# A change to a kernel

A Trainium2 kernel in raw Bass. Each change is traced through the code before it is run; then its result is given, and at the end why.

## The inputs

From the reference program:

~~~python
D_MODEL = 1024
BATCH = 1
SEQ = 1024
DEPTH = 2
DEC_BATCH = 1
DEC_SEQ = 32
PAST_LEN = 2048
CHUNK = 64
N_MIXERS = 2
N_A = (DEPTH + 1) // 2
N_B = DEPTH // 2
CONV_W = 3
CONV_HIST = CONV_W - 1
POOL_WINDOWS = (2, 4, 8, 16)
N_POOL_GROUPS = len(POOL_WINDOWS)
POOL_GROUP = D_MODEL // N_POOL_GROUPS
POOL_HIST = max(POOL_WINDOWS) - 1
D_FF = 4 * D_MODEL
D_PLE = 256
ALPHA = (2 * DEPTH) ** 0.25
BETA = (8 * DEPTH) ** -0.25
LN_EPS = 1e-5
kernel_name = "hybrid_shortconv_pool_streaming_step"
_drawn_inputs = setup_inputs
def setup_inputs(seed: int = 0) -> dict:
    key = jax.random.key(seed)
    ks = jax.random.split(key, 20)
    f32 = jnp.float32
    n = lambda k, shape, s: jax.random.normal(k, shape, f32) * s
    return {
        "x_prompt": n(ks[0], (BATCH, SEQ, D_MODEL), 1.0),
        "x_sample": n(ks[1], (DEC_BATCH, DEC_SEQ, D_MODEL), 1.0),
        "state_conv": n(ks[2], (N_A, DEC_BATCH, CONV_HIST, D_MODEL), 1.0),
        "state_pool": n(ks[3], (N_B, DEC_BATCH, POOL_HIST, D_MODEL), 1.0),
        "p_prompt": n(ks[4], (DEPTH, BATCH, SEQ, D_PLE), 1.0),
        "p_sample": n(ks[5], (DEPTH, DEC_BATCH, DEC_SEQ, D_PLE), 1.0),
        "a_w_in": n(ks[6], (N_A, D_MODEL, 3 * D_MODEL), D_MODEL ** -0.5),
        "a_conv_w": n(ks[7], (N_A, CONV_W, D_MODEL), CONV_W ** -0.5),
        "a_w_out": n(ks[8], (N_A, D_MODEL, D_MODEL), BETA * D_MODEL ** -0.5),
        "b_w_grp": n(ks[9], (N_B, N_POOL_GROUPS, POOL_GROUP, POOL_GROUP), BETA * POOL_GROUP ** -0.5),
        "b_scale": 1.0 + n(ks[10], (N_B, D_MODEL), 0.1),
        "ln1_g": 1.0 + n(ks[11], (DEPTH, D_MODEL), 0.05),
        "ln1_b": n(ks[12], (DEPTH, D_MODEL), 0.02),
        "ln2_g": 1.0 + n(ks[13], (DEPTH, D_MODEL), 0.05),
        "ln2_b": n(ks[14], (DEPTH, D_MODEL), 0.02),
        "mlp_w1": n(ks[15], (DEPTH, D_MODEL, D_FF), D_MODEL ** -0.5),
        "mlp_w2": n(ks[16], (DEPTH, D_FF, D_MODEL), BETA * D_FF ** -0.5),
        "ple_w": n(ks[17], (DEPTH, D_PLE, D_MODEL), BETA * D_PLE ** -0.5),
        "ple_gate_w": n(ks[18], (DEPTH, D_MODEL, D_MODEL), D_MODEL ** -0.5),
    }
def setup_inputs(seed=0):
    import zlib
    import numpy as np
    out = dict(_drawn_inputs(seed))
    spreads = {}
    factors = {}
    for name, (base, spread) in spreads.items():
        noise = np.random.default_rng([zlib.crc32(name.encode()), seed]).standard_normal(out[name].shape)
        drawn = base * np.exp(spread * noise) if base else spread * noise
        out[name] = __import__('jax').numpy.asarray(drawn.astype(out[name].dtype))
    for name, factor in factors.items():
        out[name] = (out[name] * factor).astype(out[name].dtype)
    return out
~~~

## The kernel

This version passes the check below. Parts that the changes do not touch are left out, as marked.

~~~python
from contextlib import ExitStack
from dataclasses import dataclass, field
import concourse.bass as bass
from concourse import mybir
F32 = mybir.dt.float32
F32R = mybir.dt.float32r
ALU = mybir.AluOpType
ACT = mybir.ActivationFunctionType
P = 128
D = 1024
KD = D // P
PROMPT, SAMPLE = 1024, 32
TOKENS = PROMPT + SAMPLE
NG = 3
TG = TOKENS // NG
TAIL = PROMPT - (NG - 1) * TG
FF = 4 * D
CHUNK = 2
NCH = FF // P // CHUNK
PLE = 256
KP = PLE // P
WINDOWS = (2, 4, 8, 16)
HIST = 15
CH = 2
DEPTH = 2
ALPHA = (2 * DEPTH) ** 0.25
EPS = 1e-5
U = 1024
GCOLS = KD * TG
LEAD = (5, 3), (9, 5)
NORMS = [("mix", 0, 0), ("mix", 0, 1), ("mix", 0, 2),
# ... lines 32 to 38 stand in the diff
    ('mix', 0, 2): (33, 34, 35, 35, 36, 36, 36, 37, 40, 40, 41, 41, 43, 44, 45, 51, 59, 60, 60, 61, 61, 64, 64, 64, 72),
    ('mlp', 0, 0): (181, 181, 181, 183, 184, 185, 185, 185, 185, 186, 187, 187, 188, 188, 189, 189, 192, 193, 193, 193, 193, 193, 193, 193, 194, 196, 196, 196, 197, 199, 199, 200, 200, 202, 202, 203, 204),
    ('mix', 1, 0): (204, 204, 205, 205, 209, 209, 209, 209, 209, 210, 211, 211, 212, 212, 212, 213, 213, 216, 216, 216, 216, 216, 216, 218, 225),
    ('mlp', 0, 1): (225, 225, 227, 227, 228, 228, 229, 230, 230, 232, 232, 232, 234, 238, 240, 240, 241, 241, 241, 241, 241, 243, 243, 243, 245, 248, 248, 248, 252, 253, 253, 257, 257, 257, 257, 258, 259),
    ('mix', 1, 1): (261, 262, 263, 263, 265, 265, 266, 267, 268, 268, 271, 272, 273, 273, 273, 276, 276, 276, 276, 277, 279, 280, 280, 280, 282),
    ('mlp', 0, 2): (282, 282, 284, 284, 287, 287, 287, 287, 289, 289, 290, 290, 291, 292, 292, 293, 294, 294, 295, 297, 297, 297, 297, 297, 297, 298, 300, 300, 300, 300, 301, 301, 302, 302, 303, 304, 305),
    ('mix', 1, 2): (305, 305, 306, 308, 309, 312, 312, 313, 313, 313, 314, 314, 315, 316, 317, 317, 320, 320, 320, 320, 320, 321, 321, 322, 322),
    ('mlp', 1, 0): (357, 357, 358, 359, 361, 362, 364, 365, 365, 366, 367, 370, 374, 380, 380, 380, 384, 384, 387, 395, 403),
    ('mlp', 1, 1): (433, 433, 434, 434, 436, 436, 436, 437, 440, 440, 440, 440, 442, 444, 445, 445, 452, 452, 454, 455, 455),
}
REFILL_LATER = {
    4: 2, 6: 1, 7: 1, 8: 1, 9: 1, 11: 1, 12: 1, 13: 1, 15: 1, 16: 2, 17: 2, 19: 1, 22: 1, 23: 1, 26: 1, 27: 1, 35: 1,
    39: 1, 44: 1, 45: 2, 46: 1, 47: 1, 48: 1, 50: 2, 52: 2, 53: 1, 57: 1, 67: 2, 69: 1, 70: 2, 73: 2, 75: 1, 77: 1, 81:
    1, 89: 1, 93: 1, 101: 1, 109: 1, 113: 1, 117: 1, 121: 1, 125: 1, 127: 1, 131: 1, 140: 2, 143: 1, 144: 2, 146: 1,
    148: 1, 151: 1, 156: 1, 157: 1, 158: 1, 159: 1, 167: 1, 171: 1, 181: 1, 183: 1, 184: 2, 185: 1, 186: 2, 187: 1, 188:
    2, 189: 1, 190: 1, 193: 1, 196: 2, 197: 1, 201: 1, 211: 1, 213: 1, 215: 1, 216: 1, 218: 1, 221: 1, 225: 1, 245: 1,
    253: 1, 261: 1, 263: 1, 267: 1, 275: 1, 280: 1, 281: 1, 283: 2, 285: 2, 287: 1, 288: 1, 290: 1, 291: 2, 295: 1, 296:
    1, 298: 1, 301: 2, 302: 1, 305: 2, 308: 2, 310: 2, 311: 1, 316: 2, 317: 1, 319: 1, 321: 1, 326: 1, 328: 2, 329: 2,
    330: 2, 331: 2, 332: 2, 333: 1, 334: 1, 336: 1, 338: 2, 339: 2, 343: 1, 344: 1, 348: 1, 349: 1, 352: 1, 359: 1, 360:
    1, 365: 1, 370: 1, 371: 1, 373: 1, 374: 1, 375: 1, 376: 1, 377: 2, 378: 2
}
@dataclass
class Unit:
    name: tuple
    row: int
    s: int
    q: int
    use: int
    before: object
@dataclass
class Step:
    kind: str
# ... lines 71 to 73 left out
    blocks: object = None
# ... lines 75 to 111 left out
    for step in plan:
        step.need = [holds[slot] for slot in step.need]
# ... lines 114 to 117 left out
        step.side = [x[:-1] + (holds[x[-1]],) if x[0] == "grp" else x for x in step.side]
    return first
def give_slots(plan, stays):
    freed = sorted(range(len(stays)), key=lambda i: stays[i][2])
    slots = {}
    for i, (name, begin, end) in enumerate(stays):
# ... lines 124 to 137 left out
        for step in plan[begin:end + 1]:
# ... lines 139 to 141 left out
    for step in plan:
        step.slots = [x[1] for x in step.units]
        step.slot = step.slots[0] if step.slots else 0
def make_plan():
    plan = []
# ... lines 147 to 149 left out
    def add(kind, **fields):
# ... lines 151 to 161 left out
    def refill(step, name, slot, conds=()):
        step.refill.append((name, slot, list(conds)))
    def token_inputs(layer, n):
        part = min(range(NG), key=lambda part: r_used.get(part, 0))
        held[n] = part
        users = [step for step in plan if step.kind == "down" and step.part == part]
        last, conds = (users[-1], [("b_full", r_used[part])]) if users else (outputs_done, [("out_added", NG * KD)])
# ... lines 169 to 219 left out
        for v, (_, groups) in enumerate(todo):
# ... lines 221 to 247 left out
    def beside(first, rows, places, grp_from=0):
        tiles[:] = tiles or [s for s in plan if s.kind not in ("ple", "refill")]
        assert len(rows) == len(places) and list(places) == sorted(places), (len(rows), places)
        for parts, place in zip(rows, places):
            assert plan.index(tiles[place]) >= first and (parts[0][0] != "grp" or plan.index(tiles[place]) > grp_from), (parts, place)
            tiles[place].side += parts
        return plan.index(tiles[places[-1]])
# ... lines 255 to 279 left out
    for step in downs[-4:-2]:
        step.before_last = True
    for step in downs[-2:]:
        step.final = True
# ... lines 284 to 294 left out
        at = max(i for i in range(marks["gates", layer, n]) if plan[i].kind == "ple")
        return at, plan[at].b + 1
    def last_down(layer, n):
        at = max(i for i in range(marks["end", layer]) if plan[i].kind == "down" and plan[i].n == n)
        return at, ("b_free", plan[at].b + 4)
    outs_at = [i for i, s in enumerate(plan) if s.kind == "out"]
    at = beside(outs_at[7], norm(("mix", 0, 0), ("out_added", 8)), PLACES["mix", 0, 0])
    assert at < marks["gates", 0, 0] - 2 * KD
    at = beside(max(at, outs_at[19]), norm(("mix", 0, 1), ("out_added", 20)), PLACES["mix", 0, 1])
    assert at < marks["before", 0, 1]
    at = beside(max(at, outs_at[23]), norm(("mix", 0, 2), ("out_added", 24)), PLACES["mix", 0, 2])
    assert at < marks["before", 0, 2]
    grp_loads(*ple_end(0, 2))
    grp_from = ple_end(0, 2)[0] + 3
    at = 0
    for n in range(NG):
        begin, done = last_down(0, n)
        at = beside(max(begin, at), norm(("mlp", 0, n), done) + pooling(n), PLACES["mlp", 0, n], grp_from=grp_from)
        ple_loads(at + 1, 1, [("grp_full", 8 * (n + 1))])
        at = beside(at, norm(("mix", 1, n), ("y_added", 8 * (n + 1))), PLACES["mix", 1, n])
        limit = marks["end", 0] if n == 0 else marks["before", 1, n]
        assert at < limit, (n, at, limit)
# ... lines 317 to 322 stand in the diff
        at = beside(max(begin, at), norm(("mlp", 1, n), done), PLACES["mlp", 1, n])
        assert at < marks["end", 1]
    return plan
def bass_streaming_trunk(nc, x_t, w_stream, p_t, vectors, conv_hist, pool_hist, y_t, conv_new, pool_new):
    plan = make_plan()
    first_units = number_units(plan)
    V_SCALE, V_LN, V_RATIO = 3 * KD, 4 * KD, 4 * KD + 4 * 2 * KD
    NV = V_RATIO + len(WINDOWS) * HIST
    with ExitStack() as ctx:
        cursor = [-(-nc.sbuf_base // 32) * 32]
        def place(name, shape, dt, at=None):
# ... lines 334 to 347 left out
        xh, _ = place("x_hi", big, F32R)
        acc, _ = place("acc", big, F32, at1)
# ... lines 350 to 352 left out
        WIN = HIST + TG + HIST
        w0, at = place("win_0", [P, 2, WIN], F32, at2)
        w1, at = place("win_1", [P, 2, WIN], F32, at)
        w2, at = place("win_2", [P, 2, WIN], F32, at)
        assert at <= at3
        row_hi, at = place("row_mean_hi", [P, 2 * CHUNK, P], F32R, at2)
        row_lo, at = place("row_mean_lo", [P, 2 * CHUNK, P], F32R, at)
        row_sum, at = place("row_sum", [P, 2 * CHUNK], F32, at)
        ident, at = place("identity", [P, P], F32, at)
        diag, at = place("rstd_diagonal", [P, 3, P], F32, at)
        assert at <= at3
        rh, at = place("r_hi", [P, NG * CHUNK * TG], F32R, at3)
        rl, at = place("r_lo", [P, NG * CHUNK * TG], F32R, at)
        tt, at = place("t", [P, 2, TG], F32, at)
        gs, at = place("y_scaled_t", [P, 2, TG], F32, at)
# ... lines 368 to 370 left out
        xraw, _ = place("x_raw", big, F32, at6)
        squares, _ = place("ln_squares", big, F32, at6)
        ws, _ = place("w_split", [P, 6, 2, U], F32R)
        UW = CH + PROMPT + CH + SAMPLE
        CW = TG + CH
        ub, at = place("u", [P, UW], F32, at7 + 4 * 2 * U * 4)
        gcs, at = place("gc", [P, NG, TG], F32, at)
        cv, at = place("conv", [P, NG, CW], F32, at)
        assert at <= at7 + 6 * 2 * U * 4
        raw, _ = place("w_raw", [P, 4, U], F32)
        w3, _ = place("win_3", [P, 2, WIN], F32)
        ones, _ = place("ones", [P, P], F32)
        ones_r, _ = place("ones_r", [P, P], F32R)
        vec, _ = place("vec", [P, NV], F32)
        zeros, _ = place("zeros", [P, 2, HIST], F32)
        chist, _ = place("conv_history", [P, KD * CH], F32)
        phist, _ = place("pool_history", [P, KD, HIST], F32)
        cnew, _ = place("conv_state", [P, KD * 2 * CH], F32)
        tails, _ = place("tails", [P, 2, KD, HIST], F32)
        s_mean, _ = place("sum_mean", [P, TG], F32)
        s_var, at = place("sum_var", [P, TG], F32)
        std, _ = place("std", [P, TG], F32, at - -(-TG * 4 // 32) * 32)
        var, _ = place("var", [P, TG], F32)
        rstd, _ = place("rstd", [P, TG], F32)
        assert cursor[0] <= nc.sbuf_usable_end, (cursor[0], nc.sbuf_usable_end)
        wa, wb = (w0, w1), (w2, w3)
        ps = ctx.enter_context(nc.psum_tensor("ps", [P, 8, 512], F32))
        LN_BANK, B_BANK, GRP_BANK, FIRST_BANK = 2, 3, 7, 3
        X_PIECES, W_PIECES = ((0, 1), (1, 2), (2, 3), (3, 4), (4, 6), (6, 8)), ((0, 1), (1, 2), (2, 3), (3, 4))
# ... lines 400 to 416 left out
        a_full, a_free, b_full, b_free = sem("a_full"), sem("a_free"), sem("b_full"), sem("b_free")
# ... lines 418 to 424 left out
        centred, squared, var_copied, std_done, rstd_done, normed, affine, ln_hi, h_ready, ln_step = (
            sem(n) for n in ("centred", "squared", "var_copied", "std_done", "rstd_done", "normed", "affine", "ln_hi", "h_ready",
                             "ln_step"))
        last_lowered, last_squared, last_normed, last_affine, last_shifted = (
            sem(n) for n in ("last_lowered", "last_squared", "last_normed", "last_affine", "last_shifted"))
        rows_summed, rows_hi, rows_ready = (sem(n) for n in ("rows_summed", "rows_hi", "rows_ready"))
        acc_summed, squares_summed, late_squares, ident_zeroed, ident_ready, diag_done, rstd_full = (
            sem(n) for n in ("acc_summed", "squares_summed", "late_squares", "ident_zeroed", "ident_ready", "diag_done", "rstd_full"))
        last_vars = sem("last_vars")
        downs = [step for step in plan if step.kind == "down"]
        last_down, last_n = downs[-2], downs[-2].n
# ... lines 436 to 439 left out
        VAR_BANKS, RSTD_BANK = (GRP_BANK, 1, LN_BANK), 1
        TOKEN_COLS = [(0, 0, P), (P, 0, P), (TG - P, 3 * P - TG, TG - 2 * P)]
        block = ctx.enter_context(nc.Block())
        def wait(eng, s, value):
            if not isinstance(value, int) or value > 0:
                eng.wait_ge(s, value)
        def blk(t, n, k):
            at = n * GCOLS + k * TG
            return t[:, at:at + TG] if isinstance(at, int) else t[:, bass.ds(at, TG)]
        def grp(t, n):
            return t[:, n * GCOLS:(n + 1) * GCOLS]
        def half(t, n, h):
            return t[:, n * GCOLS + h * GCOLS // 2:n * GCOLS + (h + 1) * GCOLS // 2]
        def sum_part(t, n, j):
            at = n * GCOLS + GCOLS // 2 + j * TG
            return t[:, at:at + TG]
        def x_piece(t, q):
            return t[:, X_PIECES[q][0] * TG:X_PIECES[q][1] * TG]
        def w_piece(t, q):
            return t[:, 0:3, W_PIECES[q][0] * P:W_PIECES[q][1] * P]
        def conv_bank(m, n, j):
            return FIRST_BANK + j if isinstance(m, int) and n == 0 else j
        def grp3(t, n):
            return grp(t, n).rearrange("p (k t) -> p k t", k=KD)
        def f32(ap):
            return ap.bitcast(F32)
        def rpart(t, n, f):
            at = (n * CHUNK + f) * TG
            return t[:, at:at + TG]
        def vcol(at):
# ... lines 470 to 474 left out
        def norm_of(i):
            kind, layer, n = NORMS[i]
            return kind, layer, n, (2 * layer + (kind == "mlp")) * 2 * KD + V_LN
# ... lines 478 to 481 left out
        def subtract_hi(eng, u, slot):
            if isinstance(slot, tuple):
                cols = slice(slot[1] * KP * TG, (slot[1] + 1) * KP * TG)
                ins = eng.tensor_tensor(rl[:, cols], raw[:, u.q, 0:KP * TG], f32(rh[:, cols]), ALU.subtract)
            else:
                ins = eng.tensor_tensor(ws[:, slot, 1, :], raw[:, u.q, :], f32(ws[:, slot, 0, :]), ALU.subtract)
# ... lines 488 to 492 left out
        def _(sp):
# ... lines 494 to 510 left out
            for q in range(2, 4):
                at, end = W_PIECES[q]
# ... lines 513 to 539 left out
            for at, end in ((0, 2), (2, 4), (4, 6), (6, 7), (7, 8)):
# ... lines 541 to 544 left out
                cols = slice(last_n * GCOLS + at * TG, last_n * GCOLS + end * TG)
# ... lines 546 to 549 left out
        def _(pe):
            def triple(out, slot, col, mov_h, mov_l, first, last):
                wh, wl = ws[:, slot, 0, col:col + P], ws[:, slot, 1, col:col + P]
                pe.matmul(out, wh, mov_h, start=first, stop=False)
                pe.matmul(out, wh, mov_l, start=False, stop=False)
                return pe.matmul(out, wl, mov_h, start=False, stop=last)
# ... lines 556 to 559 left out
            def conv_in(m):
                begins = isinstance(m, int)
                if begins:
                    for k in range(KD):
                        banks = [ps[:, FIRST_BANK + j, 0:TG] for j in range(3)]
                        first, last = k == 0, k == KD - 1
                        cols = slice(k * P, (k + 1) * P)
# ... lines 567 to 588 left out
                for n in range(1 if begins else 0, NG):
                    for j, (full, freed) in enumerate(((gc_full, gc_copied), (h_full, u_done), (gb_full, zf_done))):
# ... lines 591 to 594 left out
                        for k in range(KD):
                            if begins and j == 0 and k % (KD // 2) == 0:
                                pe.wait_ge(x_ready, n * 2 + k // (KD // 2) + 5)
                            mm = triple(ps[:, j, 0:TG], j, k * P, blk(xh, n, k), blk(xl, n, k), k == 0, k == KD - 1)
                        mm.then_inc(full, 1)
            def of_parts(n, j):
                pe.matmul(ps[:, LN_BANK, 0:TG], ones_r[:], sum_part(hh, n, j), start=True, stop=False)
                return pe.matmul(ps[:, LN_BANK, 0:TG], ones_r[:], sum_part(hl, n, j), start=False, stop=True)
            def keep_warm(count):
# ... lines 604 to 610 stand in the diff
                pe.wait_ge(r_ready, last_down.r_need)
                for i in range(2 * CHUNK):
                    r = (downs[-4 if i < CHUNK else -2].part, i % CHUNK)
                    pe.matmul(ps[:, LN_BANK, 0:TG], row_hi[:, i, :], rpart(rh, *r), start=False, stop=False)
                    pe.matmul(ps[:, LN_BANK, 0:TG], row_hi[:, i, :], rpart(rl, *r), start=False, stop=False)
                    last = pe.matmul(ps[:, LN_BANK, 0:TG], row_lo[:, i, :], rpart(rh, *r), start=False, stop=i == 2 * CHUNK - 1)
                last.then_inc(mean_full, 1)
# ... lines 618 to 631 stand in the diff
                        last = pe.matmul(ps[:, RSTD_BANK, j * P:j * P + width], ones[:], diag[:, j, skip:P], start=True, stop=True)
                    last.then_inc(rstd_full, 1)
                elif what == "mean":
                    pe.wait_ge(sum_parts, 2 * i + 1)
                    wait(pe, var_copied, i)
                    if NORMS[i][:2] == ("mix", 1):
                        pe.wait_ge(y_scaled, KD * (NORMS[i][2] + 1))
                    of_parts(NORMS[i][2], 0).then_inc(mean_full, 1)
                elif what == "var":
                    pe.wait_ge(sum_parts, 2 * i + 2)
                    pe.wait_ge(centred, 2 * i + 2)
                    of_parts(NORMS[i][2], 1).then_inc(var_full, 1)
                elif what == "grp":
                    n, m = i // KD, i % KD
                    q = m // 2
                    pe.wait_ge(w_lo, rest[0].s + 1)
                    pe.wait_ge(d_ready, n * 4 + q + 1)
                    wait(pe, y_scaled, i - 1)
                    if i % KD == 1:
                        pe.wait_ge(var_copied, NORMS.index(("mlp", 0, n)) + 1)
                    for k in range(2):
                        col = ((q % 2) * 2 + k) * 256 + (m % 2) * P
                        last = triple(ps[:, grp_bank(i), 0:TG], 4 + q // 2, col, blk(hh, n, 2 * q + k), blk(hl, n, 2 * q + k),
                                      k == 0, k == 1)
                    last.then_inc(grp_full, 1)
            def do(step):
# ... lines 658 to 666 left out
                elif step.kind == "gate":
# ... lines 668 to 673 left out
                    full_tile(step.bank, step.slot, hh, hl, step.n).then_inc(a_full, 1)
                elif step.kind == "ple":
                    wait(pe, b_free, step.b - 3)
                    for k in range(KP):
                        last = triple(ps[:, B_BANK + step.bank, 0:TG], 4 + k, step.m * P, rpart(rh, step.part, k), rpart(rl, step.part, k),
                                      k == 0, k == KP - 1)
                    last.then_inc(b_full, 1)
                elif step.kind == "up":
                    pe.wait_ge(a_free, step.a - 1)
                    full_tile(step.bank, step.slot, hh, hl, step.n).then_inc(a_full, 1)
                elif step.kind == "down":
                    if step.b == last_down.b:
                        last_mean()
# ... lines 687 to 696 stand in the diff
            for _ in range(WARM_FIRST):
                pe.matmul(ps[:, GRP_BANK, 0:P], ones[:], ones[:], start=True, stop=True)
            conv_in(0)
            with pe.Fori(1, KD) as m:
                conv_in(m)
# ... lines 702 to 704 left out
        def _(act):
            def split_hi(u, slot, conds=()):
                act.wait_ge(raw_in[u.q], u.use * 16 + 16)
                for name, value in conds:
                    wait(act, sems[name], value)
                if isinstance(slot, tuple):
                    n = slot[1]
                    act.copy(rh[:, n * KP * TG:(n + 1) * KP * TG], raw[:, u.q, 0:KP * TG]).then_inc(w_hi, 1)
                else:
                    act.copy(ws[:, slot, 0, :], raw[:, u.q, :]).then_inc(w_hi, 1)
            def row_sums(i, u):
                wait(act, rows_summed, i)
                act.wait_ge(raw_in[u.q], u.use * 16 + 16)
                act.activation(squares[:, 0:U], raw[:, u.q, :], ACT.Identity, accum_out=row_sum[:, i:i + 1]).then_inc(rows_summed, 1)
# ... lines 719 to 721 left out
            def conv_in(m):
# ... lines 723 to 725 left out
                for n in range(NG):
                    act.wait_ge(gc_full, m * 3 + (n + 1))
                    wait(act, z_ready, m * 3 + (n - 2))
                    act.copy(gcs[:, n, :], ps[:, conv_bank(m, n, 0), 0:TG]).then_inc(gc_copied, 1)
# ... lines 730 to 743 left out
                    act.sem_inc(act_passed, 1)
                    act.copy(blk(hh, n, m), gcs[:, n, :]).then_inc(z_hi_done, 1)
                    if n == NG - 1:
                        split_next(2)
            def side(what, i, *rest):
# ... lines 749 to 756 stand in the diff
                        act.wait_ge(last_normed, k + 1)
                        act.activation(blk(acc, n, k), blk(acc, n, k), ACT.Identity, bias=vcol(at + KD + k),
                                       scale=vcol(at + k)).then_inc(last_affine, 1)
                elif what == "sum_hi":
                    j, = rest
                    act.wait_ge(summed, 2 * i + j + 1)
                    act.copy(sum_part(hh, NORMS[i][2], j), (s_mean, s_var)[j][:]).then_inc(sum_hi_done, 1)
                elif what == "square":
                    n, h = NORMS[i][2], rest[0]
                    act.wait_ge(centred, 2 * i + h + 1)
                    act.activation(half(squares, n, h), half(acc, n, h), ACT.Square).then_inc(squared, 1)
                elif what == "root":
                    act.wait_ge(var_copied, i + 1)
                    wait(act, rstd_done, i)
                    act.activation(std[:], var[:], ACT.Sqrt).then_inc(std_done, 1)
                elif what == "affine":
                    kind, layer, n, at = norm_of(i)
                    q, = rest
                    act.wait_ge(normed, 2 * i + q // 2 + 1)
                    for k in range(2 * q, 2 * q + 2):
                        last = act.activation(blk(acc, n, k), blk(acc, n, k), ACT.Identity, bias=vcol(at + KD + k), scale=vcol(at + k))
                    last.then_inc(affine, 1)
                    if (kind, layer, q) == ("mlp", 0, 3):
                        act.wait_ge(affine, 4 * i + 4)
                        if n < NG - 1:
                            act.copy(tails[:, n, :, :], grp3(acc, n)[:, :, TG - HIST:TG]).then_inc(tail_saved, 1)
# ... lines 783 to 786 left out
                elif what == "hi":
                    kind, layer, n, _ = norm_of(i)
# ... lines 789 to 793 left out
                elif what == "fill":
                    n, q = i // 4, i % 4
                    ks = slice(2 * q, 2 * q + 2)
                    src, dst = grp3(acc, n)[:, ks, :], wa[i % 2]
# ... lines 798 to 868 left out
        def _(dve):
# ... lines 870 to 875 left out
            def conv_in(m):
# ... lines 877 to 881 left out
                for n in range(NG):
# ... lines 883 to 913 left out
                    dve.tensor_tensor(blk(hl, n, m), gcs[:, n, :], f32(blk(hh, n, m)), ALU.subtract).then_inc(z_ready, 1)
# ... lines 915 to 917 left out
            def then(ins):
                steps[0] += 1
                ins.then_inc(ln_step, 1)
                dve.wait_ge(ln_step, steps[0])
            def tree(part, src, tmp, out, done):
                h = GCOLS // 2
                if part == 0:
                    steps[0] += 1
                    dve.tensor_tensor(tmp[:, 0:h], src[:, 0:h], src[:, h:2 * h], ALU.add).then_inc(ln_step, 1)
                else:
                    dve.wait_ge(ln_step, steps[0])
                    then(dve.tensor_tensor(tmp[:, 0:h // 2], tmp[:, 0:h // 2], tmp[:, h // 2:h], ALU.add))
                    dve.tensor_tensor(out, tmp[:, 0:TG], tmp[:, TG:2 * TG], ALU.add).then_inc(done, 1)
            def refine(y, v, out):
                then(dve.scalar_tensor_tensor(out=out, in0=y, scalar=-0.5, in1=y, op0=ALU.mult, op1=ALU.mult))
                then(dve.tensor_tensor(out, out, v, ALU.mult))
                return dve.scalar_tensor_tensor(out=out, in0=out, scalar=1.5, in1=y, op0=ALU.add, op1=ALU.mult)
            def lower(k):
                dve.tensor_tensor(blk(acc, last_n, k), blk(acc, last_n, k), ps[:, LN_BANK, 0:TG],
                                  ALU.subtract).then_inc(last_lowered, 1)
            def over_blocks(ap):
                return ap.rearrange("p (a t) -> p a t", a=1).to_broadcast([P, KD // 2, TG])
            def half3(t, n, h):
# ... lines 941 to 955 stand in the diff
                    dve.wait_ge(rstd_done, i + 1)
                    dve.wait_ge(ident_ready, 1)
                    for j in range(3):
                        dve.tensor_scalar(diag[:, j, :], ident[:], rstd[:, j:j + 1], None, ALU.mult).then_inc(diag_done, 1)
                    dve.wait_ge(rstd_full, 1)
                    for k in range(KD):
                        dve.tensor_tensor(blk(acc, n, k), blk(acc, n, k), ps[:, RSTD_BANK, 0:TG], ALU.mult).then_inc(last_normed, 1)
                    at = norm_of(i)[3]
                    for k in range(KD - 2, KD):
                        dve.wait_ge(last_normed, k + 1)
                        dve.tensor_scalar(blk(acc, n, k), blk(acc, n, k), vcol(at + k), vcol(at + KD + k), ALU.mult, ALU.add).then_inc(last_shifted, 1)
                elif what == "sum":
                    part, (name, value) = rest
                    if part == 0:
                        dve.wait_ge(sems[name], value)
# ... lines 971 to 973 left out
                elif what == "vsum":
                    part, = rest
# ... lines 976 to 980 left out
                elif what == "sum_lo":
                    j, = rest
                    dve.wait_ge(sum_hi_done, 2 * i + j + 1)
                    dve.tensor_tensor(sum_part(hl, n, j), (s_mean, s_var)[j][:], f32(sum_part(hh, n, j)), ALU.subtract).then_inc(sum_parts, 1)
# ... lines 985 to 988 left out
                elif what == "var":
                    dve.wait_ge(var_full, i + 1)
                    wait(dve, rstd_done, i)
                    bank = rest[0] if rest else LN_BANK
                    dve.tensor_scalar(var[:], ps[:, bank, 0:TG], EPS, None, ALU.add).then_inc(var_copied, 1)
                elif what == "rstd":
                    part, = rest
# ... lines 996 to 1011 left out
                elif what == "centre_window" and rest[0] == 1:
                    n, q = i // 4, i % 4
                    dve.wait_ge(d_hi_done, i + 1)
                    for a, b, off in pieces(n):
                        last = dve.tensor_tensor(grp3(hl, n)[:, 2 * q:2 * q + 2, a:b], sums(i)[:, :, a + off:b + off],
                                                 f32(grp3(hh, n)[:, 2 * q:2 * q + 2, a:b]), ALU.subtract)
                    last.then_inc(d_ready, 1)
                elif what == "centre_window":
# ... lines 1020 to 1027 left out
                    for a, b, off in pieces(n):
                        last = dve.scalar_tensor_tensor(out=res[:, :, a + off:b + off], in0=res[:, :, a + off:b + off],
# ... lines 1030 to 1033 left out
                    for a, b, off in pieces(n):
                        last = dve.tensor_copy(grp3(hh, n)[:, 2 * q:2 * q + 2, a:b], res[:, :, a + off:b + off])
                    last.then_inc(d_hi_done, 1)
                elif what == "gadd":
# ... lines 1038 to 1041 left out
                    dve.scalar_tensor_tensor(out=blk(acc, n, m), in0=blk(acc, n, m), scalar=ALPHA, in1=gs[:, i % 2, :],
                                             op0=ALU.mult, op1=ALU.add).then_inc(y_added, 1)
            def do(step):
                if step.kind == "out":
                    n, m, i = step.n, step.m, step.a
                    dve.wait_ge(out_full, i + 1)
                    dve.scalar_tensor_tensor(out=blk(acc, n, m), in0=f32(blk(xh, n, m)), scalar=ALPHA, in1=ps[:, i % 2, 0:TG],
                                             op0=ALU.mult, op1=ALU.add).then_inc(out_free, 1)
                    dve.wait_ge(out_free, i + 1)
                    dve.scalar_tensor_tensor(out=blk(acc, n, m), in0=f32(blk(xl, n, m)), scalar=ALPHA, in1=blk(acc, n, m),
                                             op0=ALU.mult, op1=ALU.add).then_inc(out_added, 1)
                elif step.kind == "ple":
# ... lines 1054 to 1056 left out
                    dve.wait_ge(b_full, step.b + 1)
                    dve.tensor_tensor(e, e, ps[:, B_BANK + step.bank, 0:TG], ALU.mult).then_inc(b_free, 1)
                    dve.wait_ge(b_free, step.b + 1)
                    dve.scalar_tensor_tensor(out=blk(acc, n, m), in0=blk(acc, n, m), scalar=ALPHA, in1=e,
                                             op0=ALU.mult, op1=ALU.add).then_inc(gate_added, 1)
                elif step.kind == "up":
                    r = (step.part, step.mm)
                    dve.wait_ge(r_hi_done, step.t + 1)
# ... lines 1065 to 1072 stand in the diff
                                dve.wait_ge(b_free, last_down.b)
                                lower(m)
# ... lines 1075 to 1083 stand in the diff
                            dve.scalar_tensor_tensor(out=row_lo[:, i, :], in0=ones[:], scalar=row_sum[:, i:i + 1],
                                                     in1=f32(row_hi[:, i, :]), op0=ALU.mult, op1=ALU.subtract).then_inc(rows_ready, 1)
                for u, slot, _ in step.refill:
                    split_lo(u, slot)
                for x in step.side:
# ... lines 1089 to 1113 left out
        def _(pool):
# ... lines 1115 to 1118 left out
            def state(m):
# ... lines 1120 to 1126 left out
                for part, at in enumerate((PROMPT, UW - CH)):
                    col = m * 2 * CH + part * CH
                    dst = cnew[:, col:col + CH] if static else cnew[:, bass.ds(col, CH)]
                    last = pool.tensor_copy(dst, ub[:, at:at + CH])
                last.then_inc(u_saved, 1)
# ... lines 1132 to 1135 left out
            def then(ins):
                n_steps[0] += 1
                ins.then_inc(pool_step, 1)
                pool.wait_ge(pool_step, n_steps[0])
            def window_sums(w):
                n, q = w // 4, w % 4
                end = WIN if n == NG - 1 else HIST + TG
                src, dst = wa[w % 2], wb[w % 2]
# ... lines 1144 to 1146 left out
                while lag < WINDOWS[q]:
                    have += lag
                    ins = pool.tensor_tensor(dst[:, :, have:end], src[:, :, have:end], src[:, :, have - lag:end - lag], ALU.add)
                    src, dst = dst, src
                    lag *= 2
                    if lag < WINDOWS[q]:
                        then(ins)
                ins.then_inc(win_done, 1)
            for step in plan:
                for what, i, *rest in step.side:
                    if what == "fill":
                        window_sums(i)
            pool.wait_ge(d_ready, NG * len(WINDOWS))
            pool.memset(ident[:], 0.0).then_inc(ident_zeroed, 1)
# ... lines 1161 to 1172 stand in the diff
                    pool.wait_ge(squares_summed, k - 1)
                before = s_var[:] if k > 1 else blk(squares, last_n, 0)
                pool.tensor_tensor(s_var[:], before, blk(squares, last_n, k), ALU.add).then_inc(squares_summed, 1)
def kernel(**inputs):
    import numpy as np
# ... lines 1178 to 1181 left out
    def blocks(w):
# ... lines 1183 to 1220 left out
        args.append(nc.dram_tensor(name, v.shape, F32, kind="ExternalInput").ap())
    for name, shape in outs.items():
        args.append(nc.dram_tensor(name, shape, F32, kind="ExternalOutput").ap())
# ... lines 1224 to 1229 left out
~~~

## The check

Each version is built for the chip and then run in the instruction-level simulator with its race detector on. The run must end, and the outputs must be finite and agree with the reference within bounds. A version can fail by a data race, a semaphore race, a deadlock, NaN or inf, wrong values, a read of memory that it has not written, or a refusal by the build. The simulator fills memory that was never written with NaN and refuses most reads of bytes that still belong to an earlier tile.

## Change 1, to the kernel above

~~~diff
--- before.py
+++ after.py
@@ -32,7 +32,9 @@
          ("mlp", 0, 0), ("mix", 1, 0), ("mlp", 0, 1), ("mix", 1, 1), ("mlp", 0, 2), ("mix", 1, 2),
          ("mlp", 1, 0), ("mlp", 1, 1), ("mlp", 1, 2)]
 SLOTS = 4
-WARM_FIRST, WARM_ROOT = 10, 4
+WARM_FIRST, WARM_ROOT = 10, 9
+LAST_SUM = 450, 451
+LAST_COLS = (0, 256), (256, TG)
 PLACES = {
     ('mix', 0, 0): (7, 7, 9, 9, 11, 11, 11, 11, 11, 12, 12, 12, 14, 15, 15, 16, 18, 18, 18, 19, 19, 19, 19, 19, 19),
     ('mix', 0, 1): (20, 20, 20, 20, 23, 23, 23, 25, 26, 26, 26, 26, 27, 27, 27, 27, 27, 27, 27, 31, 31, 31, 31, 31, 31),
@@ -317,6 +319,8 @@
         if n < NG - 1:
             grp_loads(*ple_end(1, n))
             grp_from = ple_end(1, n)[0] + 3
+    downs_at = [i for i, s in enumerate(plan) if s.kind == "down"]
+    beside(downs_at[-5], [[("lastsum", NORMS.index(("mlp", 1, 2)), part)] for part in range(2)], LAST_SUM)
     at = 0
     for n in range(NG - 1):
         begin, done = last_down(1, n)
@@ -604,7 +608,7 @@
                 for _ in range(count):
                     pe.matmul(ps[:, 0, 0:TG], ws[:, 0, 0, 0:P], rpart(rh, 0, 0), start=True, stop=True)
             def last_mean():
-                pe.wait_ge(acc_summed, KD - 1)
+                pe.wait_ge(acc_summed, 1)
                 pe.wait_ge(var_copied, len(NORMS) - 1)
                 pe.matmul(ps[:, LN_BANK, 0:TG], ones[:], s_mean[:], start=True, stop=False)
                 pe.wait_ge(rows_ready, 2 * CHUNK)
@@ -618,14 +622,17 @@
             def side(what, i, *rest):
                 if what == "finish":
                     wait(pe, y_scaled, NG * KD)
-                    for part, (src, done, value) in enumerate(((s_var[:], squares_summed, KD - 4),
-                                                               (blk(squares, last_n, KD - 2), late_squares, 1),
-                                                               (blk(squares, last_n, KD - 1), last_squared, KD))):
+                    for part, cols, src, done, value in ((0, (0, 1, 2), s_var[:], squares_summed, KD - 4),
+                                                         (1, (0, 1), blk(squares, last_n, KD - 1), last_squared, KD),
+                                                         (2, (0, 1, 2), blk(squares, last_n, KD - 2), late_squares, 1),
+                                                         (1, (2,), blk(squares, last_n, KD - 1), last_squared, KD + 1)):
                         pe.wait_ge(done, value)
-                        for j, (at, _, _) in enumerate(TOKEN_COLS):
+                        for j in cols:
+                            at = TOKEN_COLS[j][0]
                             last = pe.matmul(ps[:, VAR_BANKS[part], j:j + 1], src[:, at:at + P], ones[:, 0:1],
                                              start=True, stop=True)
-                        last.then_inc(last_vars, 1)
+                        if cols != (0, 1):
+                            last.then_inc(last_vars, 1)
                     keep_warm(WARM_ROOT)
                     for j, (_, skip, width) in enumerate(TOKEN_COLS):
                         pe.wait_ge(diag_done, j + 1)
@@ -687,10 +694,13 @@
                     pe.wait_ge(r_ready, step.r_need)
                     for i, m in enumerate(step.blocks):
                         pe.wait_ge(b_free, step.b + (i - 3))
-                        for f in range(CHUNK):
-                            last = triple(ps[:, B_BANK + (step.bank + i) % 4, 0:TG], step.slots[f], m * P, rpart(rh, step.part, f),
-                                          rpart(rl, step.part, f), f == 0, f == CHUNK - 1)
-                        last.then_inc(b_full, 1)
+                        cut = LAST_COLS if step.final and m == KD - 1 else ((0, TG),)
+                        for at, end in cut:
+                            for f in range(CHUNK):
+                                last = triple(ps[:, B_BANK + (step.bank + i) % 4, at:end], step.slots[f], m * P,
+                                              rpart(rh, step.part, f)[:, at:end], rpart(rl, step.part, f)[:, at:end],
+                                              f == 0, f == CHUNK - 1)
+                            last.then_inc(b_full, 1)
                 for x in step.side:
                     side(*x)
             pe.wait_ge(setup, 3)
@@ -749,8 +759,9 @@
                 if what == "finish":
                     n, at = norm_of(i)[2:]
                     for k in range(KD):
-                        act.wait_ge(b_free, last_down.b + k + 1)
-                        act.activation(blk(squares, n, k), blk(acc, n, k), ACT.Square).then_inc(last_squared, 1)
+                        for j, (at0, end) in enumerate(LAST_COLS if k == KD - 1 else ((0, TG),)):
+                            act.wait_ge(b_free, last_down.b + (k + 1 + j))
+                            act.activation(blk(squares, n, k)[:, at0:end], blk(acc, n, k)[:, at0:end], ACT.Square).then_inc(last_squared, 1)
                     act.wait_ge(var_copied, i + 1)
                     act.activation(std[:, 0:3], var[:, 0:3], ACT.Sqrt).then_inc(std_done, 1)
                     for k in range(KD - 2):
@@ -941,15 +952,20 @@
                 return half(t, n, h).rearrange("p (k t) -> p k t", k=KD // 2)
             def side(what, i, *rest):
                 n = NORMS[i][2] if i < len(NORMS) else None
-                if what == "finish":
+                if what == "lastsum":
+                    part, = rest
+                    if part == 0:
+                        dve.wait_ge(b_free, last_down.b - KD)
+                    tree(part, grp(acc, n), squares[:, U:U + GCOLS // 2], s_mean[:], acc_summed)
+                elif what == "finish":
                     dve.wait_ge(last_squared, KD - 1)
                     dve.tensor_tensor(blk(squares, n, KD - 2), blk(squares, n, KD - 2), blk(squares, n, KD - 3), ALU.add).then_inc(late_squares, 1)
                     dve.wait_ge(last_vars, 1)
                     then(dve.tensor_scalar(var[:, 0:3], ps[:, VAR_BANKS[0], 0:3], EPS, None, ALU.add))
                     dve.wait_ge(last_vars, 2)
-                    then(dve.tensor_tensor(var[:, 0:3], var[:, 0:3], ps[:, VAR_BANKS[1], 0:3], ALU.add))
+                    then(dve.tensor_tensor(var[:, 0:3], var[:, 0:3], ps[:, VAR_BANKS[2], 0:3], ALU.add))
                     dve.wait_ge(last_vars, 3)
-                    dve.tensor_tensor(var[:, 0:3], var[:, 0:3], ps[:, VAR_BANKS[2], 0:3], ALU.add).then_inc(var_copied, 1)
+                    dve.tensor_tensor(var[:, 0:3], var[:, 0:3], ps[:, VAR_BANKS[1], 0:3], ALU.add).then_inc(var_copied, 1)
                     dve.wait_ge(std_done, i + 1)
                     then(dve.reciprocal(std[:, 0:3], std[:, 0:3]))
                     refine(std[:, 0:3], var[:, 0:3], rstd[:, 0:3]).then_inc(rstd_done, 1)
@@ -1065,8 +1081,6 @@
                     dve.tensor_tensor(rpart(rl, *r), tt[:, step.bank, :], f32(rpart(rh, *r)), ALU.subtract).then_inc(r_ready, 1)
                 elif step.kind == "down":
                     for i, m in enumerate(step.blocks):
-                        if step.before_last:
-                            dve.wait_ge(acc_summed, max(m, 1))
                         if step.final:
                             if m == 0:
                                 dve.wait_ge(mean_full, len(NORMS))
@@ -1075,9 +1089,11 @@
                             if m < KD - 1:
                                 lower(m + 1)
                             dve.wait_ge(last_lowered, m + 1)
-                        dve.wait_ge(b_full, step.b + (i + 1))
-                        dve.tensor_tensor(blk(acc, step.n, m), blk(acc, step.n, m), ps[:, B_BANK + (step.bank + i) % 4, 0:TG],
-                                          ALU.add).then_inc(b_free, 1)
+                        cut = LAST_COLS if step.final and m == KD - 1 else ((0, TG),)
+                        for j, (at, end) in enumerate(cut):
+                            dve.wait_ge(b_full, step.b + (i + 1 + j))
+                            cols = blk(acc, step.n, m)[:, at:end]
+                            dve.tensor_tensor(cols, cols, ps[:, B_BANK + (step.bank + i) % 4, at:end], ALU.add).then_inc(b_free, 1)
                     if step.before_last and step.blocks[0] == 0:
                         for i in range(2 * CHUNK):
                             dve.wait_ge(rows_hi, i + 1)
@@ -1161,12 +1177,6 @@
             pool.wait_ge(ident_zeroed, 1)
             pool.affine_select(ident[:], ident[:], [[-1, P]], ALU.not_equal, float(D), base=0, channel_multiplier=1).then_inc(ident_ready, 1)
             pool.wait_ge(sum_parts, 2 * (len(NORMS) - 1))
-            pool.wait_ge(b_free, last_down.b - KD)
-            for m in range(1, KD):
-                before = s_mean[:] if m > 1 else blk(acc, last_n, 0)
-                if m > 1:
-                    pool.wait_ge(acc_summed, m - 1)
-                pool.tensor_tensor(s_mean[:], before, blk(acc, last_n, m), ALU.add).then_inc(acc_summed, 1)
             for k in range(1, KD - 3):
                 pool.wait_ge(last_squared, k + 1)
                 if k > 1:
~~~

### Trace

1. The hunks, in order.
 - Constants: `WARM_ROOT` goes 4 to 9; `LAST_SUM = 450, 451` and `LAST_COLS = (0, 256), (256, TG)` are new.
 - Plan: a `lastsum` side entry is placed on two tiles.
 - PE `last_mean`: the wait on `acc_summed` goes from 7 to 1.
 - PE `finish`: the variance sums are reordered over banks 7, 1 and 2, with semaphore `last_vars`.
 - PE `down`: the last block is cut into two column pieces in one B bank, with one more `b_full`.
 - ACT `finish`: the last square is cut in two, with one more `last_squared`.
 - DVE: `lastsum` is added; the var banks are reordered; the waits on `acc_summed` go; the final add is cut, with one more `b_free`.
 - Pool: the `s_mean` loop is removed along with its `b_free` wait.

2. Placement. Does `lastsum` run before the next change to `acc`? The out, gate, up and down tiles number 24 out + 48 gate + 192 up + 192 down = 456, indices 0 to 455. `beside(downs_at[-5], ...)` asserts that tile 450 is not before `downs[-5]`. The names `before_last` and `final` cover the last four downs. If these are tiles 452 to 455, then 450 and 451 are the last ups. The plan's loop is partly left out, so the exact order is not printed; the two indices fit that layout, and nothing printed contradicts it.

3. `lastsum` on DVE. Part 0 waits `b_free >= last_down.b - KD`. Those are the adds before `downs[-4]`, all earlier in the DVE stream, so this cannot block for ever. `tree` part 0 adds two halves of 1408 columns into `squares[:, 1024:2432]`. Part 1 waits `ln_step`, folds 704 onto 704 with `then`, and writes 352 columns to `s_mean`, incrementing `acc_summed` once. PE waits for 1. Every element is written before it is read.

4. Who else uses those bytes? `row_sums` on ACT writes `squares[:, 0:U]`, that is 0 to 1023, which is disjoint. Norm ("mlp", 1, 0) used group 0, with places ending at 403; its ACT squares are awaited by DVE in the usual variance sum (its lines are partly left out). Norm ("mlp", 1, 1) uses group 1, from 2816 on. `s_mean` was last read by ACT `sum_hi` and by DVE `sum_lo`, and the latter waits `sum_hi_done` on the same DVE queue; the ("mlp", 1, 1) sums start at 433. The suspicion of an overwrite closes there, with part 1's waits on `ln_step` before it writes `s_mean` covering DVE's own read of it.

5. Removed waits. The dropped `before_last` waits kept DVE from changing `acc` under Pool's reads. Pool no longer reads `acc`; DVE itself does, in `lastsum` part 0, and part 1 waits for that on `ln_step` before the later adds. Does Pool's `s_var` loop lose protection by the removed `b_free` wait? It still waits `sum_parts >= 22` and `last_squared >= 2`. ACT produces that only after `b_free >= last_down.b + 2`, which is stronger than the removed value. `std` lies over `s_var`, and that same chain orders it after the earlier adds. No gap here.

6. Counts at the end. `downs[-1].b` is `last_down.b + 4`; its blocks are 4 to 7. For m = 7, i = 3: the pieces raise `b_full` to step.b + 4 and step.b + 5; DVE waits `i + 1 + j`, giving 4 and 5. ACT waits `last_down.b + 8` and `+ 9` for k = 7. `last_squared` is 7 after k = 6, 8 after columns 0:256 and 9 after 256:352. All waits are reachable.

7. PE variance. Token column starts are 0, 128 and 224, each 128 wide. Columns 0 and 1 read 0:256 of the last square block, ready at `last_squared` 8; column 2 reads 224:352, ready at 9. `last_vars` rises to 1 after bank 7, to 2 after bank 2 and to 3 after bank 1. DVE reads banks 7, 2 and 1 in exactly that order. While DVE reads bank 2, PE writes bank 1, so no bank is shared. `rstd` matmuls into bank 1 wait `diag_done`, which follows DVE's read of bank 1. The extra warm matmuls write bank 0 only, as four did before. These lines hold.

8. The cut down block. Do PE and DVE meet in one bank? PE runs, for m = 7:
 `for at, end in cut:` with `triple(ps[:, B_BANK + (step.bank + i) % 4, at:end], ...)` and then `last.then_inc(b_full, 1)`.
 The first trip writes columns 0:256 and raises `b_full`. The second trip writes columns 256:352 of the same bank index, since neither `step.bank` nor `i` changes. Its only PE wait, `pe.wait_ge(b_free, step.b + (i - 3))` = step.b, stands before both trips.
 DVE for j = 0 waits `b_full >= step.b + 4`, met by the first trip, and executes `tensor_tensor(cols, cols, ps[:, same bank, 0:256], ALU.add)`. Its earlier waits, `last_lowered` and b counts of previous blocks, do not involve the second trip's matmuls.

9. Does anything order that DVE read against the second trip? PE does not wait for `b_free` step.b + 4 between trips, and DVE does not wait for step.b + 5 before its first read. The six matmuls of the second trip (f = 0, 1, three each) follow immediately on the PE queue, so the overlap is the natural timing rather than a rare one. The read covers all 128 partitions, as does the write, so every quadrant coincides.

10. Do disjoint columns close it? The bytes do not overlap: 0:256 ends at byte 1024 and 256:352 begins there, both inside one 2 KiB bank. The Trainium skill's PSUM page says that a TensorE write with a VectorE read on one bank and quadrant collides even at disjoint columns, and that hardware raises an error rather than stalling. It advises guarding by bank and quadrant instead of by address. So the columns do not close it.

11. Does the second group's start flag harm the first piece's values? By the same page, `first_mm` clears bits over the bank and not data, and the first piece's accumulation is complete. DVE would read finished sums apart from the collision, so the arithmetic is right. ACT follows `b_free` step by step, and the second DVE piece follows `b_full`.

12. Forecast. The sums, counts and bank order of the variance all hold. The one open place is the split last block: DVE's read of columns 0:256 and PE's writes of 256:352 in one bank have no order between them. It occurs on every schedule, once per run. A detector that compares only bytes would let it through; one that holds to banks, as the check's mention of bank conflicts suggests, reports it. The likeliest first failure is a PSUM bank conflict.

Verdict before the run: it fails with a data race (chance of passing: 30 in 100).

### Result

The version failed with a data race.

~~~text
PsumBankConflict: PSUM bank conflict (core 0): DVE READ(ps) and the earlier PE WRITE(ps) both use PSUM bank 6, partitions 0-31, and nothing orders them: the earlier instruction is PE instruction #13177 and engine DVE is only synchronized with PE instructions through #13171.
Prior Instruction I-14532 :  PE Matmult out=[dt.float32@ps_set+3328:[[4096, 128], [1, 96]]] in=[dt.float32r@r_hi_60_set+2016:[[2112, 128], [1, 96]], dt.float32r@w_split_68_set+8064:[[12288, 128], [1, 128]]] start_tensor_calc=False stop_tensor_calc=True tile_size=(128, 128) tile_position=(0, 0)  update:S[b_full]++1
Current Instruction I-21236 : DVE TensorTensor wait:S[b_full]>=816 out=[dt.float32@acc_50_set+8096:[[8448, 128], [1, 256]]] in=[dt.float32@acc_50_set+8096:[[8448, 128], [1, 256]], dt.float32@ps_set+3072:[[4096, 128], [1, 256]]] op=AluOpType.add  update:S[b_free]++1
~~~

## Trying a fix

Steps 8 to 10 found this fault: the PE write of 96 columns at ps+3328 and the DVE read of 256 columns at ps+3072 both lie in bank 6. DVE's wait `b_full>=816` reaches only PE #13171, the end of the first piece, while #13177 ends the second.

~~~diff
--- before.py
+++ after.py
@@ -694,9 +694,9 @@
                     pe.wait_ge(r_ready, step.r_need)
                     for i, m in enumerate(step.blocks):
-                        pe.wait_ge(b_free, step.b + (i - 3))
                         cut = LAST_COLS if step.final and m == KD - 1 else ((0, TG),)
-                        for at, end in cut:
+                        for j, (at, end) in enumerate(cut):
+                            pe.wait_ge(b_free, step.b + (i + j - 3))
                             for f in range(CHUNK):
-                                last = triple(ps[:, B_BANK + (step.bank + i) % 4, at:end], step.slots[f], m * P,
+                                last = triple(ps[:, B_BANK + (step.bank + i + j) % 4, at:end], step.slots[f], m * P,
                                               rpart(rh, step.part, f)[:, at:end], rpart(rl, step.part, f)[:, at:end],
                                               f == 0, f == CHUNK - 1)
@@ -1094,5 +1094,5 @@
                             dve.wait_ge(b_full, step.b + (i + 1 + j))
                             cols = blk(acc, step.n, m)[:, at:end]
-                            dve.tensor_tensor(cols, cols, ps[:, B_BANK + (step.bank + i) % 4, at:end], ALU.add).then_inc(b_free, 1)
+                            dve.tensor_tensor(cols, cols, ps[:, B_BANK + (step.bank + i + j) % 4, at:end], ALU.add).then_inc(b_free, 1)
                     if step.before_last and step.blocks[0] == 0:
                         for i in range(2 * CHUNK):
~~~

The second piece moves to bank 3, last read by DVE for block 4. PE waits for that add, `b_free >= step.b + 1`, which needs nothing from the pieces of block 7, so no cycle arises. DVE reads the same new bank, and all increments keep their totals. Banks 1, 2 and 7 of the variance sums stay clear of it. The remaining risk is a fault hidden until now in `lastsum` or at the end, where left-out lines matter. Chance of passing: 85 in 100.

The patched version passed the check.

The pass confirms that the bank shared by the two pieces was the fault the check met; the patched version was not run on a chip. The patch cures it: the second piece now has its own bank, and both sides index it alike. The cut and its early first increment stay. It adds one wait, since the second piece now also waits for the add of block 4. The check met no further fault.

## Why change 1 failed

The rule that decides the case is in the message and in the PSUM page of the Trainium skill: two engines are kept apart by bank and quadrant, not by address. In the kernel before the change PE wrote all `TG` columns of a block before its single `b_full` increment, so DVE's wait for that count covered every matmul of the bank.

A chip could be harmed: by the PSUM page, where the two accesses meet in time, such a collision raises an error, and colliding reads mostly return wrong data, even at disjoint columns.

The trace in hindsight. Steps 8 to 10 decided it. The message settles step 12's doubt whether the detector judges by bank or by bytes: it judges by bank. Step 12's support for its guess was false, though: the check as printed does not mention bank conflicts.

Step 9's "the natural timing rather than a rare one" and step 12's "on every schedule" go further than the code, which shows only a missing order.

Step 2 rested on a plan whose loop is left out, and step 4 leaned on partly left-out lines for the `squares` bytes. The patched version leaves the `lastsum` code as it was and passed, so the run bears both out as far as the check reaches.

To carry over. When an accumulated PSUM block is cut into column pieces that are signalled separately, check that the reader of the first piece and the matmuls of the next use different banks or different quadrants, or have a wait between them.
